# A change to a kernel

A Trainium2 kernel in Tile for eight cores. Each change is traced through the code before it is run; then its result is given, and at the end why.

## The inputs

From the reference program:

~~~python
D_MODEL = 2048
BATCH = 1
SEQ = 256
DEPTH = 1
CHUNK = 64
CONV_WIDTH = 1024
CONV_K = 3
SGU_WIDTH = 1024
SGU_HEADS = 8
SGU_HEAD_DIM = SGU_WIDTH // SGU_HEADS
SGU_BLOCK = 128
N_BRANCH = 2
IN_COLS = 3 * CONV_WIDTH + 2 * SGU_WIDTH + N_BRANCH * D_MODEL
N_GROUPS = 4
EXPERTS_PER_GROUP = 4
N_EXPERTS = N_GROUPS * EXPERTS_PER_GROUP
TOP_K_INNER = 2
D_EXPERT = D_MODEL // 4
EPS = 1e-6
kernel_name = 'hybrid_shortconv_sgu_hiermoe_block'
_drawn_inputs = setup_float32
def setup_float32(seed: int = 0) -> dict:
    key = jax.random.key(0)
    ks = jax.random.split(key, 20)
    f32 = jnp.float32
    nrm = lambda k, shape, scale: jax.random.normal(k, shape, f32) * scale
    L = DEPTH
    return {
        'x': jax.random.normal(ks[0], (BATCH, SEQ, D_MODEL), f32),
        'norm_mix_g': 1.0 + nrm(ks[1], (L, D_MODEL), 0.02),
        'w_in': nrm(ks[2], (L, D_MODEL, IN_COLS), D_MODEL ** -0.5),
        'conv_w': nrm(ks[3], (L, CONV_K, CONV_WIDTH), CONV_K ** -0.5),
        'sgu_ln_g': 1.0 + nrm(ks[4], (L, SGU_WIDTH), 0.02),
        'sgu_ln_b': nrm(ks[5], (L, SGU_WIDTH), 0.02),
        'sgu_w_s': nrm(ks[6], (L, SGU_HEADS, SGU_BLOCK, SGU_BLOCK), SGU_BLOCK ** -0.5),
        'sgu_b_s': 1.0 + nrm(ks[7], (L, SGU_HEADS, SGU_BLOCK), 0.02),
        'w_up_conv': nrm(ks[8], (L, CONV_WIDTH, D_MODEL), CONV_WIDTH ** -0.5),
        'w_up_sgu': nrm(ks[9], (L, SGU_WIDTH, D_MODEL), SGU_WIDTH ** -0.5),
        'w_out': nrm(ks[10], (L, D_MODEL, D_MODEL), D_MODEL ** -0.5),
        'norm_ffn_g': 1.0 + nrm(ks[11], (L, D_MODEL), 0.02),
        'w_router_group': nrm(ks[12], (L, D_MODEL, N_GROUPS), D_MODEL ** -0.5),
        'b_router_group': nrm(ks[13], (L, N_GROUPS), 0.01),
        'w_router_expert': nrm(ks[14], (L, D_MODEL, N_EXPERTS), D_MODEL ** -0.5),
        'b_router_expert': nrm(ks[15], (L, N_EXPERTS), 0.01),
        'w_exp_gate': nrm(ks[16], (L, N_EXPERTS, D_MODEL, D_EXPERT), D_MODEL ** -0.5),
        'w_exp_up': nrm(ks[17], (L, N_EXPERTS, D_MODEL, D_EXPERT), D_MODEL ** -0.5),
        'w_exp_down': nrm(ks[18], (L, N_EXPERTS, D_EXPERT, D_MODEL), D_EXPERT ** -0.5),
        'norm_final_g': 1.0 + nrm(ks[19], (D_MODEL,), 0.02),
    }
def setup_float32(seed=0):
    import zlib
    import numpy as np
    out = dict(_drawn_inputs(seed))
    spreads = {}
    factors = {'sgu_ln_g': 8.0,
     'sgu_ln_b': 8.0,
     'sgu_b_s': 5.62,
     'norm_ffn_g': 3.001,
     'b_router_group': 8.0,
     'b_router_expert': 8.0,
     'norm_final_g': 2.91}
    for name, (base, spread) in spreads.items():
        noise = np.random.default_rng([zlib.crc32(name.encode()), seed]).standard_normal(out[name].shape)
        drawn = base * np.exp(spread * noise) if base else spread * noise
        out[name] = __import__('jax').numpy.asarray(drawn.astype(out[name].dtype))
    for name, factor in factors.items():
        out[name] = (out[name] * factor).astype(out[name].dtype)
    return out
def setup_inputs():
    return {k: jnp.asarray(v).astype(jnp.bfloat16) for k, v in setup_float32(0).items()}
~~~

## The kernel

This version passes the check below.

~~~python
import concourse.bass as bass
import concourse.tile as tile
from concourse import mybir
BF = mybir.dt.bfloat16
F16 = mybir.dt.float16
YSC = 2.0 ** -5
F32 = mybir.dt.float32
OP = mybir.AluOpType
AF = mybir.ActivationFunctionType
AX = mybir.AxisListType
ALL = ("core_a", "core_b", "hbm")
GROUPS = [list(range(8))]
EPS = 1e-6
D = 2048
C = 64
SQD = float(D) ** 0.5
WINDOW = 4
def input_shard_spec():
    return {
        "w_up_conv": (None, None, ALL),
        "w_up_sgu": (None, None, ALL),
        "w_out": (None, None, ALL),
        "norm_ffn_g": (None, ALL),
        "w_router_group": (None, ALL, None),
        "w_router_expert": (None, ALL, None),
        "w_exp_gate": (None, ALL, None, None),
        "w_exp_up": (None, ALL, None, None),
        "w_exp_down": (None, ALL, None, None),
        "norm_final_g": (ALL,),
    }
def kernel(tc, ins, outs):
    nc = tc.nc
    V, S, G, T, SP = nc.vector, nc.scalar, nc.gpsimd, nc.tensor, nc.sync
    out = outs[0]
    x = ins["x"][0]
    w_in = ins["w_in"][0]
    SYNC = mybir.DependencyInfo(mybir.DependencyClass.Sync, mybir.DependencyReason.DATA)
    from contextlib import ExitStack
    with ExitStack() as es:
        es.enter_context(nc.allow_non_contiguous_dma(reason="small parameters"))
        P1 = es.enter_context(tc.sbuf_pool(name="main", bufs=1))
        PS = es.enter_context(tc.psum_pool(name="ps", bufs=8))
        def sb(shape, dt, name, tag=None):
            return P1.tile(shape, dt, name=name, tag=tag or name)
        def bank(name, dt=F32):
            return PS.tile([128, 512] if dt == F32 else [128, 1024], dt, name=name, tag="bank")
        sp_pid = SP.partition_id()
        v_pid = V.partition_id()
        es.enter_context(tc.manual_schedule())
        wrm = sb([128, 512], BF, "wrm", "us")
        V.memset(wrm[:], 0.0)
        def keep_warm(n):
            p = bank("idle")
            for _ in range(n):
                T.matmul(p[:], wrm[:, 0:128], wrm[:], start=True, stop=True)
        keep_warm(11)
        warm = sb([128, 2], F32, "warm")
        V.memset(warm[:], 0.0)
        S.activation(warm[:, 1:2], warm[:, 0:1], AF.Gelu_apprx_tanh)
        dio = sb([128, 128], mybir.dt.int32, "dio")
        G.iota(dio[:], [[1, 128]], base=0, channel_multiplier=-1)
        diof = sb([128, 128], F32, "diof")
        V.tensor_copy(diof[:], dio[:])
        idf = sb([128, 128], F32, "idf")
        V.tensor_scalar(idf[:], diof[:], 0.0, None, OP.is_equal)
        idb = sb([128, 128], BF, "idb")
        V.tensor_copy(idb[:], idf[:])
        idh = sb([128, 128], F16, "idh")
        V.tensor_copy(idh[:], idf[:])
        utri = sb([128, 128], BF, "utri")
        V.tensor_scalar(utri[:], diof[:], 0.0, None, OP.is_gt)
        onesf = sb([128, 128], F32, "onesf")
        V.memset(onesf[:], 1.0)
        onesb = sb([128, 128], BF, "onesb")
        V.memset(onesb[:], 1.0)
        io64i = sb([128, C], mybir.dt.int32, "io64i")
        G.iota(io64i[:], [[1, C]], base=1, channel_multiplier=0)
        io64 = sb([128, C], F32, "io64")
        V.tensor_copy(io64[:], io64i[:])
        tie = sb([128, 4, 4], F32, "tie")
        V.memset(tie[:], 1.2e-38)
        for e in range(4):
            V.memset(tie[:, e, e:e + 1], 1e38)
            if e:
                V.memset(tie[:, e, 0:e], 0.0)
        tbl = sb([128, 8], F32, "tbl")
        V.memset(tbl[:, 0:4], YSC)
        V.memset(tbl[:, 4:8], 0.0)
        msk = sb([128, 2], F32, "msk")
        V.tensor_copy(msk[:, 0:1], tbl[:, bass.ds(v_pid, 1)])
        V.tensor_scalar(msk[:, 1:2], msk[:, 0:1], -1.0, YSC, OP.mult, OP.add)
        inflight = []
        def load(dst, src):
            i = SP.dma_start(out=dst, in_=src)
            if len(inflight) >= WINDOW:
                tc.add_manual_dep(i.ins, inflight[-WINDOW].ins.name, SYNC, reason="window")
            inflight.append(i)
        q4 = sp_pid & 3
        t4 = sp_pid >> 2
        qg = G.partition_id() & 3
        gmr = sb([16, 128], BF, "gmr")
        G.dma_start(out=gmr[:], in_=ins["norm_mix_g"][0].rearrange("(k p) -> k p", p=128))
        wsi = sb([128, 2, 128], BF, "wsi")
        G.dma_start(out=wsi[:], in_=ins["sgu_w_s"][0].rearrange("h i j -> i h j")[:, bass.ds(qg * 2, 2), :])
        lnb = sb([1, 256], BF, "lnb")
        G.dma_start(out=lnb[:], in_=ins["sgu_ln_b"][:, bass.ds(qg * 256, 256)])
        bsr = sb([1, 2, 128], BF, "bsr")
        G.dma_start(out=bsr[:], in_=ins["sgu_b_s"][:, bass.ds(qg * 2, 2), :])
        prm = sb([4, 256], BF, "prm")
        G.dma_start(out=prm[0:3, :], in_=ins["conv_w"][0][:, bass.ds(qg * 256, 256)])
        G.dma_start(out=prm[3:4, :], in_=ins["sgu_ln_g"][:, bass.ds(qg * 256, 256)])
        x_sb = sb([128, 2, D], BF, "x_sb")
        for hf in range(2):
            for blk in range(2):
                load(x_sb[:, blk, hf * 1024:hf * 1024 + 1024], x[blk * 128:(blk + 1) * 128, hf * 1024:hf * 1024 + 1024])
        w_pk = w_in.rearrange("(k p) c -> p k c", p=128)
        win = {}
        for nm, off in (("A", 1024 + t4 * 3072), ("B", 2048 + t4 * 1024), ("C", 0)):
            win[nm] = sb([128, 16, 256], BF, "win_" + nm)
            for q in range(4):
                load(win[nm][:, q * 4:q * 4 + 4, :], w_pk[:, q * 4:q * 4 + 4, bass.ds(q4 * 256 + off, 256)])
        wg_gate = []
        for j, off in enumerate((7168, 5120)):
            t = sb([128, 16, 256], BF, f"win_g{j}")
            wg_gate.append(t)
            for q in range(4):
                load(t[:, q * 4:q * 4 + 4, :], w_pk[:, q * 4:q * 4 + 4, bass.ds(sp_pid * 256 + off, 256)])
        wupc = sb([128, 8, 256], BF, "wupc")
        wups = sb([128, 8, 256], BF, "wups")
        for t, key in ((wups, "w_up_sgu"), (wupc, "w_up_conv")):
            for q in range(2):
                load(t[:, q * 4:q * 4 + 4, :], ins[key][0].rearrange("(k p) c -> p k c", p=128)[:, q * 4:q * 4 + 4, :])
        wout = sb([128, 16, 256], BF, "wout")
        for q in range(4):
            load(wout[:, q * 4:q * 4 + 4, :],
                 ins["w_out"][0].rearrange("(k p) c -> p k c", p=128)[:, q * 4:q * 4 + 4, :])
        wexp = {}
        for nm, key in (("g", "w_exp_gate"), ("u", "w_exp_up")):
            for e in range(2):
                wexp[nm, e] = sb([128, 16, 512], BF, f"we_{nm}{e}")
            for q in range(8):
                for e in range(2):
                    load(wexp[nm, e][:, q * 2:q * 2 + 2, :],
                         ins[key][0, e].rearrange("(k p) f -> p k f", p=128)[:, q * 2:q * 2 + 2, :])
        mhalf = sb([128, 2], F32, "mhalf")
        V.memset(mhalf[:], -0.5)
        def rpow(dst, ssum, eps, n=2):
            t = sb([128, n], F32, dst.tensor.name + "_v")
            V.tensor_scalar(t[:], ssum, eps, None, OP.add)
            G.tensor_tensor(dst, t[:], mhalf[:, 0:n], OP.pow)
        st_l = sb([128, 8, 12], F32, "st_l")
        ys_l = sb([128, 8, 2, 256], F16, "ys_l")
        mo_l = sb([128, 2080], F32, "mo_l")
        m_l = mo_l[:, 0:2048].bitcast(F16).rearrange("p (b r d t) -> p b r d t", b=2, r=8, d=2)
        o_l = mo_l[:].rearrange("p (b r c) -> p b r c", b=2, r=8)
        lg_l = sb([128, 8, 42], F32, "lg_l")
        ysf = ys_l[:].rearrange("p a b c -> p (a b c)").bitcast(BF)
        y_l = [ysf[:, j * 1024:j * 1024 + 1024].rearrange("p (r c) -> p r c", r=8) for j in range(2)]
        y_x = [ysf[:, j:j + 2048].rearrange("p (r c) -> p r c", r=8) for j in (2048, 0, 2048)]
        o_x = sb([128, 2, 8, 130], F32, "o_x")
        h_l = o_x[:].rearrange("p b r c -> p (b r c)")[:, 0:2048].bitcast(BF).rearrange("p (b r c) -> p b r c", b=2, r=8)
        cc = es.enter_context(tc.collective(
            replica_groups=GROUPS, sems=17,
            shared_outs=[st_l[:], ys_l[:], mo_l[:], lg_l[:], o_x[:]]))
        semi = iter(cc.sems)
        def send(dst, src, pat="R p f -> S p R f", **kw):
            s = next(semi)
            kw = kw or dict(repeat=pat)
            inc = cc.remote_dma_broadcast_einops(dst, src, remote_sem=s, **kw)
            return lambda: cc.wait_inc(s, inc, acquire=[dst])
        junk = sb([128, 1024], BF, "junk")
        junk2 = sb([128, 1024], BF, "junk2", "hres")
        ssx = sb([128, 2, 2], F32, "ssx")
        ssx2 = sb([128, 2], F32, "ssx2")
        rs = sb([128, 2], F32, "rs")
        xs = x_sb[:].bitcast(F16)
        xo = sb([128, 2, 256], BF, "xo")
        for hf in range(2):
            cols = slice(hf * 1024, hf * 1024 + 1024)
            S.activation(junk[:], x_sb[:, 0, cols], AF.Square, accum_out=ssx[:, 0, hf:hf + 1])
            V.scalar_tensor_tensor(junk2[:], x_sb[:, 1, cols], 1.0, x_sb[:, 1, cols], OP.mult, OP.mult,
                                   accum_out=ssx[:, 1, hf:hf + 1])
        S.copy(xo[:], x_sb[:, :, bass.ds(S.partition_id() * 256, 256)])
        V.scalar_tensor_tensor(ssx2[:], ssx[:, :, 0], D * EPS, ssx[:, :, 1], OP.add, OP.add)
        G.tensor_tensor(rs[:], ssx2[:], mhalf[:], OP.pow)
        z = sb([128, 2, 258], F32, "z")
        G.memset(z[:, :, 0:2], 0.0)
        gmix = sb([128, 16], F32, "gmix")
        pgm = bank("pgm", BF)
        T.transpose(pgm[:, 0:16], gmr[:], idb[0:16, 0:16])
        V.tensor_scalar(gmix[:], pgm[:, 0:16], SQD, None, OP.mult)
        WT = sb([128, 2, 128], BF, "WT")
        Tm = sb([128, 2, 128], F32, "Tm")
        lnbb = sb([128, 256], BF, "lnbb")
        pw = bank("pw", BF)
        pT = bank("pT")
        T.matmul(pT[:, 256:512], onesb[0:1, :], lnb[:], start=True, stop=True)
        S.copy(lnbb[:], pT[:, 256:512])
        for hd in range(2):
            T.transpose(pw[:, hd * 128:hd * 128 + 128], wsi[:, hd, :], idb[:])
        S.copy(WT[:].rearrange("p h i -> p (h i)"), pw[:, 0:256])
        G.memset(WT[64:128, :, 0:64], 0.0)
        for hf in range(2):
            for blk in range(2):
                cols = slice(hf * 1024, hf * 1024 + 1024)
                V.tensor_scalar(xs[:, blk, cols], x_sb[:, blk, cols], rs[:, blk:blk + 1], None, OP.mult)
        keep_warm(7)
        xT = sb([128, 16, 256], F16, "xT")
        for kg in range(4):
            pt = bank("pt", F16)
            for k4 in range(4):
                k = kg * 4 + k4
                for blk in range(2):
                    T.transpose(pt[:, k4 * 256 + blk * 128:k4 * 256 + blk * 128 + 128],
                                xs[:, blk, k * 128:k * 128 + 128], idh[:])
            if kg % 2:
                for k4 in range(4):
                    k = kg * 4 + k4
                    S.activation(xT[:, k, :], pt[:, k4 * 256:k4 * 256 + 256], AF.Copy, scale=gmix[:, k:k + 1])
            else:
                V.tensor_tensor(xT[:, kg * 4:kg * 4 + 4, :], pt[:].rearrange("p (k t) -> p k t", k=4),
                                gmix[:, kg * 4:kg * 4 + 4].unsqueeze(2).to_broadcast([128, 4, 256]), OP.mult)
        for hd in range(2):
            hs = slice(hd * 128, hd * 128 + 128)
            T.matmul(pT[:, hs], lnbb[:, hs], WT[:, hd, :], start=True, stop=False)
            T.matmul(pT[:, hs], onesb[0:1, :], bsr[:, hd, :], start=False, stop=True)
        S.activation(Tm[:].rearrange("p h i -> p (h i)"), pT[:, 0:256], AF.Copy, scale=msk[:, 1:2])
        pprm = bank("pprm", BF)
        for hd in range(2):
            T.transpose(pprm[:, hd * 4:hd * 4 + 4], prm[:, hd * 128:hd * 128 + 128], idb[0:4, 0:4])
        cwl = pprm[:, 0:8].rearrange("p (h q) -> p h q", h=2)
        lngf = sb([128, 2], F32, "lngf")
        V.tensor_scalar(lngf[:], cwl[:, :, 3], msk[:, 1:2], None, OP.mult)
        cwf = sb([128, 2, 3], F32, "cwf")
        V.tensor_scalar(cwf[:], cwl[:, :, 0:3], msk[:, 0:1], None, OP.mult)
        rows = sb([1, 532], BF, "rows")
        G.dma_start(out=rows[:, 0:256], in_=ins["norm_ffn_g"][:, :])
        G.dma_start(out=rows[:, 256:512], in_=ins["norm_final_g"][:].unsqueeze(0))
        G.dma_start(out=rows[:, 512:516], in_=ins["b_router_group"][:, :])
        G.dma_start(out=rows[:, 516:532], in_=ins["b_router_expert"][:, :])
        wr = sb([128, 2, 20], BF, "wr")
        G.dma_start(out=wr[:, :, 0:4], in_=ins["w_router_group"][0].rearrange("(k p) g -> p k g", p=128))
        G.dma_start(out=wr[:, :, 4:20], in_=ins["w_router_expert"][0].rearrange("(k p) g -> p k g", p=128))
        def proj(nm, cb, ks=range(16)):
            p = pj[nm, cb]
            for k in ks:
                T.matmul(p[:, 0:256], win[nm][:, k, cb * 128:cb * 128 + 128], xT[:, k, :], start=k == 0, stop=k == 15)
        pj = {}
        vg = sb([128, 2, 256], F32, "vg")
        cA = sb([128, 2, 256], F32, "cA", "th1")
        for cb in range(2):
            pj["A", cb] = bank(f"pA{cb}")
            proj("A", cb)
            S.activation(vg[:, cb, :], pj["A", cb][:, 0:256], AF.Gelu_apprx_tanh)
            V.tensor_copy(cA[:, cb, :], pj["A", cb][:, 0:256])
        pbc = bank("pbc")
        pbr = bank("pbr")
        T.matmul(pbc[:], onesb[0:1, :], rows[:, 0:512], start=True, stop=True)
        T.matmul(pbr[:, 0:20], onesb[0:1, :], rows[:, 512:532], start=True, stop=True)
        for j in range(2):
            T.matmul(pbr[:, 20 + j:21 + j], rows[:, j * 128:j * 128 + 128], onesb[0:1, 0:1], start=True, stop=True)
        gffn = sb([128, 256], F32, "gffn")
        gfin = sb([128, 256], F32, "gfin")
        rbf = sb([128, 22], F32, "rbf")
        S.copy(gffn[:], pbc[:, 0:256])
        S.activation(gfin[:], pbc[:, 256:512], AF.Copy, scale=SQD)
        V.tensor_copy(rbf[:], pbr[:, 0:22])
        pj["B", 0] = bank("pB0")
        proj("B", 0, range(8))
        pvT = bank("pvT")
        for blk in range(2):
            for cb in range(2):
                T.transpose(pvT[:, blk * 256 + cb * 128:blk * 256 + cb * 128 + 128],
                            vg[:, cb, blk * 128:blk * 128 + 128], idf[:])
        stt = sb([128, 12], F32, "stt")
        for blk in range(2):
            V.bn_stats(stt[:, blk * 6:blk * 6 + 6], pvT[:, blk * 256:blk * 256 + 256])
        got_st = send(st_l[:], stt[:])
        proj("B", 0, range(8, 16))
        ug = sb([128, 2, 256], F32, "ug")
        ugl = sb([128, 2, 256], F32, "ugl", "th0")
        tu = sb([128, 2, 2, 128], F32, "tu", "gl0")
        cv = sb([128, 2, 256], F32, "cv")
        mv = sb([128, 2, 2], F32, "mv")
        rstd = sb([128, 2], F32, "rstd")
        xh = sb([128, 2, 256], F16, "xh")
        nmr = sb([128, 2], F32, "nmr")
        def after_b(cb):
            p = pj["B", cb][:, 0:256]
            V.tensor_tensor(z[:, cb, 2:258], p, cA[:, cb, :], OP.mult)
            S.activation(ug[:, cb, :], p, AF.Gelu_apprx_tanh)
            S.activation(cv[:, cb, :], z[:, cb, 0:256], AF.Copy, scale=cwf[:, cb, 0:1])
            G.tensor_tensor(tu[:, cb], ug[:, cb, :].rearrange("p (b i) -> p b i", b=2),
                            Tm[:, cb, :].unsqueeze(1).to_broadcast([128, 2, 128]), OP.mult)
            V.scalar_tensor_tensor(cv[:, cb, :], z[:, cb, 1:257], cwf[:, cb, 1:2], cv[:, cb, :], OP.mult, OP.add)
            V.scalar_tensor_tensor(cv[:, cb, :], z[:, cb, 2:258], cwf[:, cb, 2:3], cv[:, cb, :], OP.mult, OP.add)
        after_b(0)
        pj["B", 1] = bank("pB1")
        proj("B", 1)
        got_st()
        for blk in range(2):
            stb = sb([128, 4, 6], F32, f"stb{blk}")
            V.tensor_copy(stb[:], st_l[:, 4:8, blk * 6:blk * 6 + 6])
            V.bn_aggr(mv[:, blk, :], stb[:].rearrange("p r s -> p (r s)"))
        rpow(rstd[:], mv[:, :, 1], EPS)
        after_b(1)
        V.scalar_tensor_tensor(nmr[:], mv[:, :, 0], -1.0, rstd[:], OP.mult, OP.mult)
        for blk in range(2):
            S.activation(xh[:, blk, :], pvT[:, blk * 256:blk * 256 + 256], AF.Identity,
                         bias=nmr[:, blk:blk + 1], scale=rstd[:, blk:blk + 1])
        for cb in range(2):
            S.activation(ugl[:, cb, :], ug[:, cb, :], AF.Copy, scale=lngf[:, cb:cb + 1])
        tuf = tu[:].rearrange("p h b i -> p h (b i)")
        for cb in range(2):
            pj["C", cb] = bank(f"pC{cb}")
            proj("C", cb)
            V.tensor_tensor(cv[:, cb, :], pj["C", cb][:, 0:256], cv[:, cb, :], OP.mult)
            V.tensor_tensor(tuf[:, cb, :], tuf[:, cb, :], cv[:, cb, :], OP.add)
        ys = sb([128, 2, 256], F16, "ys")
        for hd in range(2):
            pm = bank(f"pm{hd}")
            for blk in range(2):
                T.matmul(pm[:, blk * 128:blk * 128 + 128], xh[:, blk, hd * 128:hd * 128 + 128], WT[:, hd, :],
                         start=True, stop=True)
            V.tensor_tensor(ugl[:, hd, :], pm[:, 0:256], ugl[:, hd, :], OP.mult)
            V.tensor_tensor(ys[:, hd, :], ugl[:, hd, :], tuf[:, hd, :], OP.add)
        got_ys = send(ys_l[:], ys[:], "R p a f -> S p R a f")
        wrf = sb([128, 2, 20], F32, "wrf")
        for j in range(2):
            G.tensor_scalar(wrf[:, j, :], wr[:, j, :], rbf[:, 20 + j:21 + j], None, OP.mult)
        fl = "p c t -> p (c t)"
        pgate = [bank(f"pgate{j}") for j in range(2)]
        def gate(j, db):
            for k in range(16):
                T.matmul(pgate[j][:, db * 256:db * 256 + 256], wg_gate[j][:, k, db * 128:db * 128 + 128], xT[:, k, :],
                         start=k == 0, stop=k == 15)
        th = []
        for j, db in ((0, 0), (0, 1), (1, 0), (1, 1)):
            gate(j, db)
            if db:
                t = sb([128, 2, 256], F32, f"th{j}")
                S.activation(t[:].rearrange(fl), pgate[j][:], AF.Tanh, scale=0.5)
                th.append(t)
        dume = sb([128, 1], F32, "dume")
        S.activation(dume[:], th[1][:, 0, 0:1], AF.Exp)
        wd = {}
        for f in range(4):
            t = sb([128, 2, D], BF, f"wd{f}", ("win_A", "win_B", "win_C", "win_g0")[f])
            for e in range(2):
                wd[e, f] = t[:, e]
                load(wd[e, f], ins["w_exp_down"][0, e].rearrange("(f p) c -> f p c", p=128)[f])
        got_ys()
        pup = {}
        for blk in range(2):
            for j, wt in ((1, wups), (0, wupc)):
                p = bank(f"pup{j}{blk}")
                pup[j, blk] = p
                for db in range(2):
                    for k in range(8):
                        T.matmul(p[:, db * 128:db * 128 + 128], wt[:, k, db * 128:db * 128 + 128],
                                 ys_l[:, 4 * j + k // 2, k % 2, blk * 128:blk * 128 + 128], start=k == 0, stop=k == 7)
        keep_warm(6)
        mT = sb([128, 2, 2, 128], F16, "mT")
        ma = sb([128, 2, 2, 128], F32, "ma", "gl0")
        mb = sb([128, 2, 2, 128], F32, "mb", "gl1")
        got_m = []
        pv3 = lambda p: p[:, 0:256].rearrange("p (d t) -> p d t", d=2)
        for blk in range(2):
            tb = slice(blk * 128, blk * 128 + 128)
            V.scalar_tensor_tensor(mb[:, blk], th[0][:, :, tb], 1.0, pv3(pup[1, blk]), OP.add, OP.mult)
            V.scalar_tensor_tensor(ma[:, blk], th[1][:, :, tb], 1.0, pv3(pup[0, blk]), OP.add, OP.mult)
            V.tensor_tensor(mT[:, blk], ma[:, blk], mb[:, blk], OP.add)
            got_m.append(send(m_l[:, blk].rearrange("p r d t -> p r (d t)"), mT[:, blk].rearrange("p d t -> p (d t)")))
        hres = sb([128, 2, 256], F32, "hres")
        hb = sb([128, 2, 256], BF, "hb")
        hT = sb([128, 2, 256], F32, "hT", "th1")
        sq = sb([128, 256], BF, "sq")
        lgp = sb([128, 2, 21], F32, "lgp")
        got_h = []
        plg = bank("plg")
        po = [bank(f"po{blk}") for blk in range(2)]
        pht = [bank(f"pht{blk}") for blk in range(2)]
        def logits(blk):
            for j in range(2):
                T.matmul(plg[:, blk * 20:blk * 20 + 20], hT[:, blk, j * 128:j * 128 + 128], wrf[:, j, :],
                         start=j == 0, stop=j == 1)
            V.tensor_copy(lgp[:, blk, 0:20], plg[:, blk * 20:blk * 20 + 20])
        for blk in range(2):
            got_m[blk]()
            for k in range(16):
                T.matmul(po[blk][:, 0:256], m_l[:, blk, k // 2, k % 2, :], wout[:, k, :], start=k == 0, stop=k == 15)
            if blk:
                logits(0)
            V.scalar_tensor_tensor(hres[:, blk, :], po[blk][:, 0:256], 0.5 / YSC, xo[:, blk, :], OP.mult, OP.add)
            for j in range(2):
                T.transpose(pht[blk][:, j * 128:j * 128 + 128], hres[:, blk, j * 128:j * 128 + 128], idf[:])
            S.copy(hT[:, blk, :], pht[blk][:, 0:256])
            S.activation(sq[:], hres[:, blk, :], AF.Square, accum_out=lgp[:, blk, 20:21])
            V.tensor_tensor(hb[:, blk, :], hres[:, blk, :], gffn[:], OP.mult)
            if blk == 0:
                got_h.append(send(h_l[:, 0], hb[:, 0, :]))
        logits(1)
        keep_warm(24)
        got_lg = send(lg_l[:], lgp[:].rearrange("p b q -> p (b q)"))
        got_h.append(send(h_l[:, 1], hb[:, 1, :]))
        got_lg()
        lgs = sb([128, 2, 20], F32, "lgs")
        ss2 = sb([128, 2], F32, "ss2")
        rs2 = sb([128, 2], F32, "rs2")
        lgv = lg_l[:].rearrange("p r (b q) -> p b q r", b=2)
        V.tensor_reduce(ss2[:], lgv[:, :, 20, :], AX.X, OP.add)
        rpow(rs2[:], ss2[:], D * EPS)
        for blk in range(2):
            V.tensor_reduce(lgs[:, blk, :], lgv[:, blk, 0:20, :], AX.X, OP.add)
        L = sb([128, 2, 20], F32, "L")
        V.tensor_tensor(L[:], lgs[:], rs2[:].unsqueeze(2).to_broadcast([128, 2, 20]), OP.mult)
        V.scalar_tensor_tensor(L[:], L[:], SQD, rbf[:, 0:20].unsqueeze(1).to_broadcast([128, 2, 20]), OP.mult, OP.add)
        L10 = L[:].rearrange("p b (g e) -> p (b g) e", e=4)
        mx = sb([128, 10], F32, "mx")
        V.tensor_reduce(mx[:], L10, AX.X, OP.max)
        E = sb([128, 2, 20], F32, "E")
        E10 = E[:].rearrange("p b (g e) -> p (b g) e", e=4)
        V.tensor_tensor(E10, L10, mx[:].unsqueeze(2).to_broadcast([128, 10, 4]), OP.subtract)
        S.activation(E[:], E[:], AF.Exp)
        GT = sb([128, 10, 4, 4], F32, "GT")
        Lp = L10.unsqueeze(2).to_broadcast([128, 10, 4, 4])
        Le = L10.unsqueeze(3).to_broadcast([128, 10, 4, 4])
        V.tensor_tensor(GT[:], Lp, Le, OP.subtract)
        V.tensor_tensor(GT[:], GT[:], tie[:].unsqueeze(1).to_broadcast([128, 10, 4, 4]), OP.is_ge)
        rank = sb([128, 2, 5, 4], F32, "rank")
        V.tensor_reduce(rank[:].rearrange("p b g e -> p (b g) e"), GT[:], AX.X, OP.add)
        ohg = sb([128, 2, 4], F32, "ohg")
        V.tensor_scalar(ohg[:], rank[:, :, 0, :], 0.0, None, OP.is_equal)
        Ab = sb([128, 2, 4, 4], BF, "Ab")
        for blk in range(2):
            V.scalar_tensor_tensor(Ab[:, blk], rank[:, blk, 1:5, :], 1.5,
                                   ohg[:, blk].unsqueeze(2).to_broadcast([128, 4, 4]), OP.is_lt, OP.mult)
        A16 = Ab[:].rearrange("p b g e -> p b (g e)")
        pp = bank("pp")
        T.matmul(pp[:, 0:16], utri[:], A16[:, 0, :], start=True, stop=True)
        T.matmul(pp[:, 16:32], onesb[:], A16[:, 0, :], start=True, stop=False)
        T.matmul(pp[:, 16:32], utri[:], A16[:, 1, :], start=False, stop=True)
        for blk in range(2):
            T.matmul(pp[:, 32:48], onesb[:], A16[:, blk, :], start=blk == 0, stop=blk == 1)
        pos = sb([128, 2, 16], F32, "pos")
        V.scalar_tensor_tensor(pos[:], pp[:, 0:32].rearrange("p (b e) -> p b e", b=2), 1.0, A16, OP.add, OP.mult)
        Pob = sb([128, 2, 2, C], BF, "Pob")
        def own_onehot(src):
            V.tensor_tensor(Pob[:], io64[:].unsqueeze(1).unsqueeze(1).to_broadcast([128, 2, 2, C]),
                            src[:, :, bass.ds(v_pid * 2, 2)].unsqueeze(3).to_broadcast([128, 2, 2, C]), OP.is_equal)
            G.tensor_copy(Po[:], Pobf)
        Po = sb([128, 2, 2 * C], F32, "Po")
        Pobf = Pob[:].rearrange("p b e s -> p b (e s)")
        own_onehot(pos)
        cmax = sb([128, 1], F32, "cmax")
        V.tensor_reduce(cmax[:], pp[:, 32:48], AX.X, OP.max)
        cnt = sb([128, 1], mybir.dt.int32, "cnt")
        V.tensor_copy(cnt[:], cmax[:])
        got_h[0]()
        got_h[1]()
        x2T = sb([128, 16, 2 * C], BF, "x2T", "wupc")
        def gather():
            for kg in range(4):
                pgt = bank("pgt")
                for k4 in range(4):
                    k = kg * 4 + k4
                    for blk in range(2):
                        T.matmul(pgt[:, k4 * 128:k4 * 128 + 128], h_l[:, blk, k // 2, (k % 2) * 128:(k % 2) * 128 + 128],
                                 Pobf[:, blk, :], start=blk == 0, stop=blk == 1)
                if kg % 2:
                    V.tensor_copy(x2T[:, kg * 4:kg * 4 + 4, :], pgt[:].rearrange("p (k s) -> p k s", k=4))
                else:
                    S.copy(x2T[:, kg * 4:kg * 4 + 4, :], pgt[:].rearrange("p (k s) -> p k s", k=4))
        gather()
        RW = sb([128, 2, 3], F32, "RW")
        ws = sb([128, 2], F32, "ws")
        pgs = sb([128, 2], F32, "pgs")
        V.tensor_reduce(pgs[:], E[:, :, 0:4], AX.X, OP.add)
        WE = sb([128, 2, 16], F32, "WE")
        V.tensor_tensor(WE[:], A16, E[:, :, 4:20], OP.mult)
        V.tensor_reduce(ws[:], WE[:], AX.X, OP.add)
        V.tensor_tensor(ws[:], ws[:], pgs[:], OP.mult)
        V.reciprocal(ws[:], ws[:])
        V.tensor_tensor(RW[:, :, 1:3], WE[:, :, bass.ds(v_pid * 2, 2)], ws[:].unsqueeze(2).to_broadcast([128, 2, 2]), OP.mult)
        V.tensor_copy(RW[:, :, 0], rs2[:])
        Pall2 = sb([128, 2, 2, 16, C], BF, "Pall2", "win_g1")
        Pall = Pall2[:, 0]
        GtX = Pall2[:, 1].rearrange("p b e s -> p (b e s)").rearrange("p (b r t) -> p b r t", b=2, r=8)
        Gt = sb([128, 2, 8, 128], BF, "Gt", "xT")
        def all_onehots(src):
            for blk in range(2):
                V.tensor_tensor(Pall[:, blk], io64[:].unsqueeze(1).to_broadcast([128, 16, C]),
                                src[:, blk, :].unsqueeze(2).to_broadcast([128, 16, C]), OP.is_equal)
        def transpose_onehots(dst):
            for blk in range(2):
                pgT = bank("pgT", BF)
                for r in range(8):
                    T.transpose(pgT[:, r * 128:r * 128 + 128],
                                Pall[:, blk, 2 * r:2 * r + 2, :].rearrange("p e s -> p (e s)"), idb[:])
                S.copy(dst[:, blk], pgT[:].rearrange("p (r t) -> p r t", r=8))
        all_onehots(pos)
        rss = sb([128, 3], F32, "rss")
        tg = sb([128, 512], F32, "tg", "th0")
        hid = sb([128, 512], BF, "hid", "hidb")
        def gate_up(hT_, gt_):
            pge = bank("pge")
            pue = bank("pue")
            for k in range(16):
                for e in range(2):
                    T.matmul(pge[e * 64:e * 64 + 64, :], x2T[:, k, e * C:e * C + C], wexp["g", e][:, k, :],
                             start=k == 0, stop=k == 15)
            psl = bank("psl")
            for blk in range(2):
                T.matmul(psl[:, 0:3], Po[:, blk, :], RW[:, blk, :], start=blk == 0, stop=blk == 1)
            V.tensor_scalar(rss[:, 0:1], psl[:, 0:1], 0.5 * SQD, None, OP.mult)
            V.tensor_tensor(rss[:, 1:2], rss[:, 0:1], psl[:, 0:1], OP.mult)
            for e in range(2):
                q = slice(e * 64, e * 64 + 64)
                V.scalar_tensor_tensor(rss[q, 2:3], rss[q, 1:2], SQD, psl[q, 1 + e:2 + e], OP.mult, OP.mult)
            S.activation(tg[:], pge[:], AF.Tanh, scale=rss[:, 0:1])
            V.scalar_tensor_tensor(tg[:], tg[:], 1.0, pge[:], OP.add, OP.mult)
            transpose_onehots(gt_)
            for k in range(16):
                for e in range(2):
                    T.matmul(pue[e * 64:e * 64 + 64, :], x2T[:, k, e * C:e * C + C], wexp["u", e][:, k, :],
                             start=k == 0, stop=k == 15)
            for hf in range(2):
                cs2 = slice(hf * 256, hf * 256 + 256)
                V.scalar_tensor_tensor(hid[:, cs2], pue[:, cs2], rss[:, 2:3], tg[:, cs2], OP.mult, OP.mult)
                phT = bank("phT", BF)
                for f in range(2):
                    T.transpose(phT[:, f * 128:f * 128 + 128], hid[:, hf * 256 + f * 128:hf * 256 + f * 128 + 128], idb[:])
                (V.tensor_copy if hf else S.copy)(hT_[:, hf * 2:hf * 2 + 2, :],
                                                  phT[:, 0:256].rearrange("p (f s) -> p f s", f=2))
        hidT = sb([128, 4, 128], BF, "hidT")
        gate_up(hidT, Gt)
        def wcols(e, f, j):
            hf, rq = j // 2, j % 2
            return wd[e, f].rearrange("p (r h c) -> p r h c", r=8, h=2)[:, rq * 4:rq * 4 + 4, hf, :]
        yo = sb([128, 2, 8, 128], BF, "yo", "wups")
        def down(hT_, on_half):
            py = [bank(f"py{j}") for j in range(4)]
            for f in range(4):
                for j in range(4):
                    for e in range(2):
                        T.matmul(py[j][e * 64:e * 64 + 64, :], hT_[:, f, e * 64:e * 64 + 64], wcols(e, f, j),
                                 start=f == 0, stop=f == 3)
            for hf in range(2):
                for rq in range(2):
                    on_half(hf, rq, py[hf * 2 + rq][:].rearrange("p (r c) -> p r c", r=4))
        posx = sb([128, 2, 16], F32, "posx")
        obx = sb([128, 2, 130], F32, "obx", "vg")
        hidX = sb([128, 4, 128], BF, "hidX", "mT")
        yx = yo[:].rearrange("p a r c -> p (a r c)").rearrange("p (r a c) -> p r a c", r=8, a=2)
        def more(p):
            V.tensor_scalar(posx[:], pos[:], float(-C * p), None, OP.add)
            own_onehot(posx)
            gather()
            all_onehots(posx)
            gate_up(hidX, GtX)
            def put(hf, rq, src):
                (V.tensor_copy if rq else S.copy)(yx[:, rq * 4:rq * 4 + 4, hf, :], src)
            down(hidX, put)
            send(y_x[p - 1], yx.rearrange("p r a c -> p r (a c)"), rearrange="R P S F -> S P R F")()
            for blk in range(2):
                pz = bank("pz")
                for r in range(8):
                    T.matmul(pz[:, 0:256], GtX[:, blk, r, :], y_x[p - 1][:, r, :], start=r == 0, stop=r == 7)
                V.tensor_tensor(hres[:, blk, :], pz[:, 0:256], hres[:, blk, :], OP.add)
        got_y = []
        def put(hf, rq, src):
            (V.tensor_copy if rq else S.copy)(yo[:, hf, rq * 4:rq * 4 + 4, :], src)
            if rq:
                got_y.append(send(y_l[hf], yo[:, hf], rearrange="R P S F -> S P R F"))
        down(hidT, put)
        ob = sb([128, 2, 130], F32, "ob")
        pacc = {}
        got_o = []
        for hf in range(2):
            for blk in range(2):
                pacc[blk, hf] = bank(f"pacc{blk}{hf}")
                T.matmul(pacc[blk, hf][:, 0:128], idf[:], hres[:, blk, hf * 128:hf * 128 + 128], start=True, stop=False)
        for hf in range(2):
            got_y[hf]()
            for blk in range(2):
                p = pacc[blk, hf][:, 0:128]
                for r in range(8):
                    T.matmul(p, Gt[:, blk, r, :], y_l[hf][:, r, :], start=False, stop=r == 7)
                V.tensor_tensor(ob[:, blk, hf * 64:hf * 64 + 64].bitcast(BF), p, gfin[:, hf * 128:hf * 128 + 128], OP.mult)
                S.activation(sq[:, 0:128], p, AF.Square, accum_out=ob[:, blk, 128 + hf:129 + hf])
                if hf:
                    got_o.append(send(o_l[:, blk], ob[:, blk, :]))
        for hf in range(2):
            for blk in range(2):
                V.tensor_copy(hres[:, blk, hf * 128:hf * 128 + 128], pacc[blk, hf][:, 0:128])
        nmax = nc.values_load(cnt[0:1, 0:1], engines=[mybir.EngineType.PE, mybir.EngineType.DVE,
                                                      mybir.EngineType.Activation, mybir.EngineType.Pool],
                              min_val=0, max_val=256)
        with tc.If(nmax > C):
            for blk in range(2):
                got_o[blk]()
            more(1)
            with tc.If(nmax > 2 * C):
                more(2)
                with tc.If(nmax > 3 * C):
                    more(3)
            got_x = []
            G.memset(obx[:, :, 129:130], 0.0)
            for blk in range(2):
                V.tensor_tensor(obx[:, blk, 0:128].bitcast(BF), hres[:, blk, :], gfin[:], OP.mult)
                S.activation(sq[:], hres[:, blk, :], AF.Square, accum_out=obx[:, blk, 128:129])
                got_x.append(send(o_x[:, blk], obx[:, blk, :]))
            for blk in range(2):
                got_x[blk]()
                V.tensor_copy(o_l[:, blk], o_x[:, blk])
        fss = sb([128, 2], F32, "fss")
        rsf = [sb([128, 1], F32, f"rsf{blk}") for blk in range(2)]
        ofin = sb([128, 2, 8, 256], BF, "ofin", "we_g0")
        for blk in range(2):
            got_o[blk]()
            V.tensor_reduce(fss[:, blk:blk + 1], o_l[:, blk, :, 128:130], AX.XY, OP.add)
            rpow(rsf[blk][:], fss[:, blk:blk + 1], D * EPS, 1)
            dst = out[0, blk * 128:blk * 128 + 128, :].rearrange("p (r c) -> p r c", r=8)
            for h in range(2):
                a, b, c = h * 4, h * 4 + 3, h * 4 + 4
                V.tensor_scalar(ofin[:, blk, a:b, :], o_l[:, blk, a:b, 0:128].bitcast(BF), rsf[blk][:], None, OP.mult)
                S.activation(ofin[:, blk, b:c, :], o_l[:, blk, b:c, 0:128].bitcast(BF), AF.Copy, scale=rsf[blk][:])
                SP.dma_start(out=dst[:, a:c, :], in_=ofin[:, blk, a:c, :])
~~~

## The check

Each version is built for the chip and then run in the instruction-level simulator with its race detector on. The run must end, and the outputs must be finite and agree with the reference within bounds. A version can fail by a data race, a semaphore race, a deadlock, NaN or inf, wrong values, a read of memory that it has not written, or a refusal by the build. The simulator fills memory that was never written with NaN and refuses most reads of bytes that still belong to an earlier tile. Tile gives a tile its slot at its first write; tiles of one tag take their slots in the order in which the code first writes them, while other ready work may be reordered; a deadlock over slots is found when the kernel is built.

## Change 1, to the kernel above

~~~diff
--- before.py
+++ after.py
@@ -1,6 +1,8 @@
 import concourse.bass as bass
 import concourse.tile as tile
 from concourse import mybir
+from concourse.libnrt import PhysicalAddress
+from concourse.replica_groups import get_dma_mask_from_physical, logical_to_physical_core_id
 BF = mybir.dt.bfloat16
 F16 = mybir.dt.float16
 YSC = 2.0 ** -5
@@ -44,6 +46,7 @@
             return P1.tile(shape, dt, name=name, tag=tag or name)
         def bank(name, dt=F32):
             return PS.tile([128, 512] if dt == F32 else [128, 1024], dt, name=name, tag="bank")
+        pid = nc.partition_id()
         sp_pid = SP.partition_id()
         v_pid = V.partition_id()
         es.enter_context(tc.manual_schedule())
@@ -160,7 +163,7 @@
         o_x = sb([128, 2, 8, 130], F32, "o_x")
         h_l = o_x[:].rearrange("p b r c -> p (b r c)")[:, 0:2048].bitcast(BF).rearrange("p (b r c) -> p b r c", b=2, r=8)
         cc = es.enter_context(tc.collective(
-            replica_groups=GROUPS, sems=17,
+            replica_groups=GROUPS, sems=18,
             shared_outs=[st_l[:], ys_l[:], mo_l[:], lg_l[:], o_x[:]]))
         semi = iter(cc.sems)
         def send(dst, src, pat="R p f -> S p R f", **kw):
@@ -348,7 +351,9 @@
             t = sb([128, 2, D], BF, f"wd{f}", ("win_A", "win_B", "win_C", "win_g0")[f])
             for e in range(2):
                 wd[e, f] = t[:, e]
-                load(wd[e, f], ins["w_exp_down"][0, e].rearrange("(f p) c -> f p c", p=128)[f])
+            for cs in ((slice(0, 1024), slice(1024, 2048)) if f == 3 else (slice(0, 2048),)):
+                for e in range(2):
+                    load(wd[e, f][:, cs], ins["w_exp_down"][0, e].rearrange("(f p) c -> f p c", p=128)[f][:, cs])
         got_ys()
         pup = {}
         for blk in range(2):
@@ -540,14 +545,18 @@
         yo = sb([128, 2, 8, 128], BF, "yo", "wups")
         def down(hT_, on_half):
             py = [bank(f"py{j}") for j in range(4)]
-            for f in range(4):
+            for f in range(3):
                 for j in range(4):
                     for e in range(2):
                         T.matmul(py[j][e * 64:e * 64 + 64, :], hT_[:, f, e * 64:e * 64 + 64], wcols(e, f, j),
-                                 start=f == 0, stop=f == 3)
-            for hf in range(2):
-                for rq in range(2):
-                    on_half(hf, rq, py[hf * 2 + rq][:].rearrange("p (r c) -> p r c", r=4))
+                                 start=f == 0, stop=False)
+            for rq in range(2):
+                for hf in range(2):
+                    j = hf * 2 + rq
+                    for e in range(2):
+                        T.matmul(py[j][e * 64:e * 64 + 64, :], hT_[:, 3, e * 64:e * 64 + 64], wcols(e, 3, j),
+                                 start=False, stop=True)
+                    on_half(hf, rq, py[j][:].rearrange("p (r c) -> p r c", r=4))
         posx = sb([128, 2, 16], F32, "posx")
         obx = sb([128, 2, 130], F32, "obx", "vg")
         hidX = sb([128, 4, 128], BF, "hidX", "mT")
@@ -559,7 +568,7 @@
             all_onehots(posx)
             gate_up(hidX, GtX)
             def put(hf, rq, src):
-                (V.tensor_copy if rq else S.copy)(yx[:, rq * 4:rq * 4 + 4, hf, :], src)
+                (V.tensor_copy if hf else S.copy)(yx[:, rq * 4:rq * 4 + 4, hf, :], src)
             down(hidX, put)
             send(y_x[p - 1], yx.rearrange("p r a c -> p r (a c)"), rearrange="R P S F -> S P R F")()
             for blk in range(2):
@@ -569,13 +578,12 @@
                 V.tensor_tensor(hres[:, blk, :], pz[:, 0:256], hres[:, blk, :], OP.add)
         got_y = []
         def put(hf, rq, src):
-            (V.tensor_copy if rq else S.copy)(yo[:, hf, rq * 4:rq * 4 + 4, :], src)
+            (V.tensor_copy if hf else S.copy)(yo[:, hf, rq * 4:rq * 4 + 4, :], src)
             if rq:
                 got_y.append(send(y_l[hf], yo[:, hf], rearrange="R P S F -> S P R F"))
         down(hidT, put)
         ob = sb([128, 2, 130], F32, "ob")
         pacc = {}
-        got_o = []
         for hf in range(2):
             for blk in range(2):
                 pacc[blk, hf] = bank(f"pacc{blk}{hf}")
@@ -588,8 +596,34 @@
                     T.matmul(p, Gt[:, blk, r, :], y_l[hf][:, r, :], start=False, stop=r == 7)
                 V.tensor_tensor(ob[:, blk, hf * 64:hf * 64 + 64].bitcast(BF), p, gfin[:, hf * 128:hf * 128 + 128], OP.mult)
                 S.activation(sq[:, 0:128], p, AF.Square, accum_out=ob[:, blk, 128 + hf:129 + hf])
-                if hf:
-                    got_o.append(send(o_l[:, blk], ob[:, blk, :]))
+        so = [next(semi), next(semi)]
+        for arm in tc.SwitchCoreId([mybir.EngineType.Pool]):
+            base = arm.logical - arm.logical % 8
+            phys = [logical_to_physical_core_id(base + r, arm.node_id_4, trn_type="TRN2") for r in range(8)]
+            to = PhysicalAddress.from_phys(phys[0], node_id=arm.node_id_4)
+            masks = [get_dma_mask_from_physical(p, phys[0]) for p in phys]
+            me = arm.logical % 8
+            for blk in range(2):
+                cc.remote_dma(o_l[:, blk, me, :], ob[:, blk, :], remote_sem=so[blk], pid=to.pnc,
+                              routing_id=to.rid, dma_engine_mask=masks[me])
+            if me == 0:
+                for blk in range(2):
+                    cc.wait_inc(so[blk], sum(bin(m).count("1") for m in masks), acquire=[o_l[:, blk]])
+        fss = sb([128, 2], F32, "fss")
+        rsf = [sb([128, 1], F32, f"rsf{blk}") for blk in range(2)]
+        ofin = sb([128, 2, 8, 256], BF, "ofin", "we_g0")
+        def final(src):
+            for blk in range(2):
+                V.tensor_reduce(fss[:, blk:blk + 1], src[:, blk, :, 128:130], AX.XY, OP.add)
+                rpow(rsf[blk][:], fss[:, blk:blk + 1], D * EPS, 1)
+                dst = out[0, blk * 128:blk * 128 + 128, :].rearrange("p (r c) -> p r c", r=8)
+                for h in range(2):
+                    a, b, c = h * 4, h * 4 + 3, h * 4 + 4
+                    V.tensor_scalar(ofin[:, blk, a:b, :], src[:, blk, a:b, 0:128].bitcast(BF), rsf[blk][:], None, OP.mult)
+                    S.activation(ofin[:, blk, b:c, :], src[:, blk, b:c, 0:128].bitcast(BF), AF.Copy, scale=rsf[blk][:])
+                    SP.dma_start(out=dst[:, a:c, :], in_=ofin[:, blk, a:c, :])
+        with tc.If(pid == 0):
+            final(o_l)
         for hf in range(2):
             for blk in range(2):
                 V.tensor_copy(hres[:, blk, hf * 128:hf * 128 + 128], pacc[blk, hf][:, 0:128])
@@ -597,8 +631,6 @@
                                                       mybir.EngineType.Activation, mybir.EngineType.Pool],
                               min_val=0, max_val=256)
         with tc.If(nmax > C):
-            for blk in range(2):
-                got_o[blk]()
             more(1)
             with tc.If(nmax > 2 * C):
                 more(2)
@@ -612,17 +644,4 @@
                 got_x.append(send(o_x[:, blk], obx[:, blk, :]))
             for blk in range(2):
                 got_x[blk]()
-                V.tensor_copy(o_l[:, blk], o_x[:, blk])
-        fss = sb([128, 2], F32, "fss")
-        rsf = [sb([128, 1], F32, f"rsf{blk}") for blk in range(2)]
-        ofin = sb([128, 2, 8, 256], BF, "ofin", "we_g0")
-        for blk in range(2):
-            got_o[blk]()
-            V.tensor_reduce(fss[:, blk:blk + 1], o_l[:, blk, :, 128:130], AX.XY, OP.add)
-            rpow(rsf[blk][:], fss[:, blk:blk + 1], D * EPS, 1)
-            dst = out[0, blk * 128:blk * 128 + 128, :].rearrange("p (r c) -> p r c", r=8)
-            for h in range(2):
-                a, b, c = h * 4, h * 4 + 3, h * 4 + 4
-                V.tensor_scalar(ofin[:, blk, a:b, :], o_l[:, blk, a:b, 0:128].bitcast(BF), rsf[blk][:], None, OP.mult)
-                S.activation(ofin[:, blk, b:c, :], o_l[:, blk, b:c, 0:128].bitcast(BF), AF.Copy, scale=rsf[blk][:])
-                SP.dma_start(out=dst[:, a:c, :], in_=ofin[:, blk, a:c, :])
+            final(o_x)
~~~

### Trace

1. The diff in order.
- Imports `PhysicalAddress`, `get_dma_mask_from_physical`, `logical_to_physical_core_id`.
- `pid = nc.partition_id()`: a register value on the engines.
- `sems=17` becomes `sems=18`.
- `wd` loads: f=3 is loaded as two column halves per expert, in a slot of tag `win_g0`.
- `down`: f=3 is taken per bank, with rq outer and hf inner; banks `py0..py3`.
- Both `put` functions choose the engine by `hf` instead of `rq`; buffers `yx` and `yo`.
- `got_o` and its broadcasts go; `so`, a `SwitchCoreId` block on Pool and `remote_dma` into core 0's `o_l` replace them.
- `fss`, `rsf`, `ofin` (tag `we_g0`) and a function `final` are placed before the overflow block; `final(o_l)` runs under `If(pid == 0)`.
- The overflow block loses its `got_o` waits and the copy of `o_x` to `o_l`, and ends with `final(o_x)`. The old tail is removed.

2. Semaphores: does 18 cover the takers? st 1, ys 1, m 2, h 2, lg 1, y 2 makes 9; `so` 2 makes 11; `more` three times makes 14; `o_x` 2 makes 16. 16 is at most 18, and 17 was likewise above the 16 taken before. All cores trace the same order, so the names match. Closed.

3. `wd` loads: do the halves cover what is read? For f=0..2 the slice is 0:2048, e=0 then e=1. For f=3 there are four loads: e0 and e1 of 0:1024, then e0 and e1 of 1024:2048. `wcols` views the columns as r=8, h=2, c=128 and takes `rq * 4:rq * 4 + 4`: rq=0 is columns 0..1023 and rq=1 is 1024..2047. All bytes are written under the names they are read by. Loads grow from 8 to 10; the window dependency uses `inflight[-WINDOW]` as before. Closed.

4. `down`: does any bank lose its accumulation? Bank py[0]: f=0 with start on partitions 0-63 (e=0) and 64-127 (e=1), f=1 and f=2 without, then f=3 with stop for both e, then the read by `on_half`. The Trainium skill's PSUM page says a start clears bits only on the quadrants written, so the e halves do not disturb each other. The visit order is j = 0, 2, 1, 3, each once. While `S.copy` reads py[0], TensorE writes py[2], another bank. Closed.

5. `put`: the calls are (hf0,rq0), (hf1,rq0), (hf0,rq1), (hf1,rq1). The send fires at rq=1, first for hf=0 and then hf=1, so `got_y[0]` belongs to `y_l[0]` and `got_y[1]` to `y_l[1]`. `yo[:, hf]` has both rq quarters written by then. In `more` the first index is rq in `yx[:, rq * 4:rq * 4 + 4, hf, :]`, unchanged by the diff. Closed.

6. Remote writes to core 0: might another core write `o_l` while core 0 still reads `m_l`, which shares `mo_l`? A sender's `ob` follows `got_y[0]()` and `got_y[1]()`, which need core 0's y sends. Those follow py, hence the earlier `po` matmuls that read `m_l` on the same TensorE, whose matmuls complete in program order by the skill's TensorE page. Closed. Each core writes its own row `me` of 130 floats, so rows do not overlap. Core 0 waits for the sum of the mask bit counts on each of two separate semaphores. How `remote_dma` counts its increments is not among the printed lines, and no fault rests on it.

7. Core 0's wait on Pool: can the others fail to send? Its y sends come earlier in the code under `manual_schedule`, and its own two sends come before its waits. No cycle from this. Only core 0 writes `out` in the common case; which copy the check reads is not printed.

8. Tags of the moved tail. `ofin = sb([128, 2, 8, 256], BF, "ofin", "we_g0")` takes 2*8*256*2 = 8192 bytes. `wexp["g", 0]` is created by `sb([128, 16, 512], BF, f"we_{nm}{e}")`; with no tag given, the tag is the name, `we_g0`. The pool is `bufs=1`. One slot therefore serves both tiles, and `ofin` may take it only when `wexp["g", 0]` has been released, which depends on all of its accessors.

9. Who are the accessors of `wexp["g", 0]`? The line in `gate_up` is `T.matmul(pge[...], x2T[:, k, e * C:e * C + C], wexp["g", e][:, k, :], ...)`. The first call is `gate_up(hidT, Gt)`, before everything in question. The others are `gate_up(hidX, GtX)` inside `more(p)`, traced for p = 1, 2, 3 inside `with tc.If(nmax > C)` and its nested blocks. They are traced whatever the run-time count is. In each, k runs 0..15 and e=0 reads this tile.

10. Where is the first write of `ofin`? Before the change it was in the tail, after the overflow block, so the last reader (p=3, k=15) stood before it. After the change the first write is `V.tensor_scalar(ofin[:, blk, a:b, :], ...)` with blk=0, h=0, in `final(o_l)` under `If(pid == 0)`. The code places that block ahead of `tc.If(nmax > C)`.

11. Can the order resolve? The write of `ofin` needs the slot; the slot needs the release of `we_g0`; the release needs the matmuls of `more(3)`. Those are in a block after the `pid` block. VectorE would have to pass the `pid` block first: `more` itself has VectorE work (`V.tensor_scalar(posx[:], ...)`), and `posx` feeds the one-hots that `gather` uses. Could the later block be pulled ahead? An `If` block is scheduled as a unit, `manual_schedule` keeps the code's order, and inside the overflow block `final(o_x)` also writes the same `ofin`. Moreover `hres`, which `more` accumulates into, is copied after the `pid` block. The write waits for readers that wait for the write. This is a cycle over a slot, found when the kernel is built.

12. Could it be a stale read instead? That would need the slot handed over while later reads of the old tile remain; the release that depends on every accessor rules this out. Of the other moved tiles, `fss`, `rsf0` and `rsf1` have tags of their own. `obx` on `vg` and `hidX` on `mT` keep their places.

13. Weighing: the column split, the reordered `down`, the engine swaps and the semaphore count all hold. The remote counts and the single-core output remain unproved but need a run. The slot cycle over `we_g0` does not depend on data or schedule and comes at the build, before any run. The forecast is a deadlock.

Verdict before the run: it deadlocks (chance of passing: 4 in 100).

### Result

The version deadlocked.

~~~text
concourse.bass_interp.DeadlockException: Deadlock detected!
Tile ofin_2286 (needed by I-2287, BassTileConditionalBlock from kernel.py::625) is waiting for a slot of tag 'we_g0' of pool 'main' (bufs=1); all of that tag's slots are held by we_g0_219.
If the tiles on a line above must be live at the same time, raise bufs= for their tag or give some of them another tag.
Core 0, ins I-2308, InstTensorCopy from kernel.py::629 deadlocked waiting for instruction I-2287, BassTileConditionalBlock from kernel.py::625 to start in instruction I-2308
Core 0, ins I-2309, InstTensorCopy from kernel.py::629 deadlocked waiting for instruction I-2308, InstTensorCopy from kernel.py::629 to start in instruction I-2309
Core 0, ins I-2310, InstTensorCopy from kernel.py::629 deadlocked waiting for instruction I-2309, InstTensorCopy from kernel.py::629 to start in instruction I-2310
Core 0, ins I-2313, InstTensorLoad from kernel.py::630 deadlocked waiting for instruction I-2287, BassTileConditionalBlock from kernel.py::625 to start in instruction I-2313
Core 0, ins I-2314, InstTensorLoad from kernel.py::630 deadlocked waiting for instruction I-2287, BassTileConditionalBlock from kernel.py::625 to start in instruction I-2314
Core 0, ins I-2316, InstTensorLoad from kernel.py::630 deadlocked waiting for instruction I-2311, InstTensorCopy from kernel.py::629 to start in instruction I-2316
Core 0, ins I-2319, InstRegisterAlu from kernel.py::630 deadlocked waiting for instruction I-2315, InstTensorLoad from kernel.py::630 to start in instruction I-2319
Core 0, ins I-2321, InstRegisterAlu from kernels/tile_ow
~~~

## Trying a fix

Steps 8 to 11 found it: `ofin_2286` in block I-2287, line 625, wants `we_g0`, held by `we_g0_219`. Tag `wout` has 8192 bytes and no later reader. `final(o_x)` also issues on SP, absent from `nmax`'s engines; Activation is listed. The message is cut.

~~~diff
--- before.py
+++ after.py
@@ -612,5 +612,5 @@
         fss = sb([128, 2], F32, "fss")
         rsf = [sb([128, 1], F32, f"rsf{blk}") for blk in range(2)]
-        ofin = sb([128, 2, 8, 256], BF, "ofin", "we_g0")
+        ofin = sb([128, 2, 8, 256], BF, "ofin", "wout")
         def final(src):
             for blk in range(2):
@@ -622,5 +622,5 @@
                     V.tensor_scalar(ofin[:, blk, a:b, :], src[:, blk, a:b, 0:128].bitcast(BF), rsf[blk][:], None, OP.mult)
                     S.activation(ofin[:, blk, b:c, :], src[:, blk, b:c, 0:128].bitcast(BF), AF.Copy, scale=rsf[blk][:])
-                    SP.dma_start(out=dst[:, a:c, :], in_=ofin[:, blk, a:c, :])
+                    S.dma_start(out=dst[:, a:c, :], in_=ofin[:, blk, a:c, :])
         with tc.If(pid == 0):
             final(o_l)
~~~

The last readers of `wout` are the `po` matmuls, all before `final(o_l)`, so its slot is released without the overflow block. Both tiles take 8192 bytes, so the pool does not grow. Output stores move to Activation, which holds both conditions. Still untested are the `remote_dma` counts and ordering, and an output written by core 0 alone, which the deadlock may have hidden. Chance of passing: 70 in 100.

The patched version was refused by the build.

~~~text
ValueError: tc.If if_I-2325: instruction I-5694 in arm block tile_context_88_test_kernel_if_I-2325_false executes on engine SP, but the condition value is only available on Activation, DVE, PE, Pool — engines without the condition value skip the If's arms entirely, so this work would never execute and anything synchronizing with it would deadlock at the join. Make the condition value available on SP (e.g. values_load(..., engines=...) or alloc_registers(..., engines=...) that include it), or move this work out of the If.
~~~

### A second try, on top of the first

The first slot fault no longer shows, and the build now reaches another one; the patch fell short on engines. The message is uncut: if_I-2325 has I-5694 on SP in its false arm, but its value exists only on Activation, DVE, PE and Pool. Those are the four engines in the `values_load` of `nmax`. Change 1 brought `final(o_x)`, with its four output stores, under `tc.If(nmax > C)`; before, every output store stood outside. Moving the stores to Activation took the written SP work out of the true arm, yet the false arm has none in the code, so I-5694 is likely added work that balances the stores' counts. The repair can give SP the condition, as the message offers. All nested overflow blocks use the same `nmax`, so one list covers them.

~~~diff
--- before.py
+++ after.py
@@ -629,5 +629,6 @@
                 V.tensor_copy(hres[:, blk, hf * 128:hf * 128 + 128], pacc[blk, hf][:, 0:128])
         nmax = nc.values_load(cnt[0:1, 0:1], engines=[mybir.EngineType.PE, mybir.EngineType.DVE,
-                                                      mybir.EngineType.Activation, mybir.EngineType.Pool],
+                                                      mybir.EngineType.Activation, mybir.EngineType.Pool,
+                                                      mybir.EngineType.SP],
                               min_val=0, max_val=256)
         with tc.If(nmax > C):
~~~

All five engines then hold `nmax`, so work added to either arm, on SP included, runs and reaches the join. `cnt` is ready well before the load, and SP has no work that could hold it in a cycle. The slot change stays. What remains untested is the run itself: the `remote_dma` counts, their ordering against core 0's wait, and output from core 0 alone. Chance of passing: 72 in 100.

The patched version passed the check.

The run confirms the patch, not run on a chip: it cures both faults and keeps what the change set out to do. `ofin` could also take tag `x_sb`, also 8192 bytes and last read earlier. The move of the stores to Activation is not proven needed. That I-5694 balances the stores' counts was a guess at work that no printed line shows.

## Why change 1 failed

Two rules decide the case. Tile releases a tile only after all its accessors, so a tile in a `bufs=1` pool cannot take the slot before the last reader traced in a later block. An engine without an `If`'s condition value skips its arms, by the second build's refusal. Before the change, the first write of `ofin` and every output store came after the overflow block.

On a chip. The build stops while the instructions are being ordered, so no program exists and nothing reaches a chip.

The trace in hindsight. The forecast was right, and by the real cause: steps 8 to 11 find it. Step 13 says that the slot cycle comes at the build; the trace does not look at the second fault, SP work in an arm of a condition that SP did not hold. Change 1 itself wrote such work there, the output stores of `final(o_x)`; the instruction that the message names is another one, in the false arm.

Step 2 counts rightly: the code's `send` calls before the overflow block are st 1, ys 1, m 2, h 2, lg 1 and y 2, which is 9; `so` 2, `more` 3 and `o_x` 2 give 16. Before, `got_o` took 2 in place of `so`, also 16.

Step 7 is false where it speaks of "Core 0's wait on Pool": by default `cc.wait_inc` only declares the count and itself holds no engine, in a Switch arm too, and core 0's later accesses of `o_l[:, blk]` wait for it. The forecast does not rest on this. Step 6 left open how `remote_dma` counts its increments, since those lines are not printed. The first result settles neither that doubt nor step 7's single-core output; the patched version keeps both and passed the check.

To carry over. When a block that first writes a tile is moved earlier, list every access to the earlier tile whose slot it must take, including accesses inside later conditional blocks, and check that all of them still come before the write. When work moves under a condition, check that every engine with work in either arm, work that the build adds included, holds the condition's value.
